# A change to a kernel

A Trainium2 kernel in Tile. Each change is traced through the code before it is run; then its result is given, and at the end why.

## The inputs

From the reference program:

~~~python
D_MODEL = 1024
BATCH = 1
SEQ = 256
DEPTH = 2
DEC_BATCH = 1
DEC_SEQ = 32
PAST_LEN = 512
CHUNK = 64
N_META = 16
H_RET = 4
DK_RET = D_MODEL // 8
DV_RET = 2 * DK_RET
H_SB = 8
D_SB = D_MODEL // 8
Q_BLOCK = 128
POOL_WINDOWS = (2, 4, 8, 16)
N_POOL_GROUPS = 4
D_POOL = D_MODEL
DG_POOL = D_POOL // N_POOL_GROUPS
POOL_BUF = max(POOL_WINDOWS) - 1
N_BRANCH = 3
D_BRANCH = D_MODEL
D_FF = ((8 * D_MODEL // 3 + 127) // 128) * 128
ROPE_BASE = 10000.0
LN_EPS = 1e-5
ALPHA = (2 * DEPTH) ** 0.25
BETA = (8 * DEPTH) ** -0.25
IN_SPLITS = (H_RET * DK_RET, H_RET * DK_RET, H_RET * DV_RET, H_RET * DV_RET,
             H_SB * D_SB, H_SB * D_SB, H_SB * D_SB, D_POOL, N_BRANCH * D_MODEL)
D_IN = sum(IN_SPLITS)
kernel_name = 'hybrid_retention_stickbreak_pool_stream'
_drawn_inputs = setup_inputs
def setup_inputs(seed: int = 0) -> dict:
    key = jax.random.key(seed)
    ks = jax.random.split(key, 20)
    f32 = jnp.float32
    nrm = lambda k, shape: jax.random.normal(k, shape, f32)
    return {
        'x_prompt': nrm(ks[0], (BATCH, SEQ, D_MODEL)),
        'x_sample': nrm(ks[1], (DEC_BATCH, DEC_SEQ, D_MODEL)),
        'cache_sb_k': nrm(ks[2], (DEPTH, DEC_BATCH, PAST_LEN, H_SB, D_SB)),
        'cache_sb_v': nrm(ks[3], (DEPTH, DEC_BATCH, PAST_LEN, H_SB, D_SB)),
        'state_ret': 0.5 * nrm(ks[4], (DEPTH, DEC_BATCH, H_RET, DK_RET, DV_RET)),
        'state_pool': nrm(ks[5], (DEPTH, DEC_BATCH, POOL_BUF, D_POOL)),
        'meta_tokens': nrm(ks[6], (N_META, D_MODEL)),
        'w_in': nrm(ks[7], (DEPTH, D_MODEL, D_IN)) * D_MODEL ** -0.5,
        'ret_norm_g': 1.0 + 0.1 * nrm(ks[8], (DEPTH, H_RET, DV_RET)),
        'pool_mix_w': nrm(ks[9], (DEPTH, N_POOL_GROUPS, DG_POOL, DG_POOL)) * DG_POOL ** -0.5,
        'pool_scale': 1.0 + 0.1 * nrm(ks[10], (DEPTH, D_POOL)),
        'w_branch': nrm(ks[11], (DEPTH, N_BRANCH, D_BRANCH, D_MODEL)) * (D_BRANCH ** -0.5 * BETA),
        'w_out': nrm(ks[12], (DEPTH, D_MODEL, D_MODEL)) * (D_MODEL ** -0.5 * BETA),
        'ffn1_up': nrm(ks[13], (DEPTH, D_MODEL, 2 * D_FF)) * D_MODEL ** -0.5,
        'ffn1_down': nrm(ks[14], (DEPTH, D_FF, D_MODEL)) * (D_FF ** -0.5 * BETA),
        'ffn2_up': nrm(ks[15], (DEPTH, D_MODEL, 2 * D_FF)) * D_MODEL ** -0.5,
        'ffn2_down': nrm(ks[16], (DEPTH, D_FF, D_MODEL)) * (D_FF ** -0.5 * BETA),
        'ln_g': 1.0 + 0.1 * nrm(ks[17], (DEPTH, 3, D_MODEL)),
        'ln_b': 0.02 * nrm(ks[18], (DEPTH, 3, D_MODEL)),
    }
def setup_inputs(seed=0):
    import zlib
    import numpy as np
    out = dict(_drawn_inputs(seed))
    spreads = {}
    factors = {'cache_sb_k': 7.931,
     'cache_sb_v': 3.026,
     'state_pool': 3.698,
     'ret_norm_g': 6.93,
     'pool_scale': 4.793}
    for name, (base, spread) in spreads.items():
        noise = np.random.default_rng([zlib.crc32(name.encode()), seed]).standard_normal(out[name].shape)
        drawn = base * np.exp(spread * noise) if base else spread * noise
        out[name] = jnp.asarray(drawn.astype(out[name].dtype))
    for name, factor in factors.items():
        out[name] = (out[name] * factor).astype(out[name].dtype)
    return out
~~~

## The kernel

This version passes the check below. Parts that the changes do not touch are left out, as marked.

~~~python
import math
from contextlib import ExitStack
import numpy as np
import concourse.bass as bass
import concourse.tile as tile
from concourse import mybir
from concourse._compat import with_exitstack
F32 = mybir.dt.float32
F32R = mybir.dt.float32r
AF = mybir.ActivationFunctionType
ALU = mybir.AluOpType
D = 1024
KD = 8
SEQ = 256
DEPTH = 2
SMP = 32
PAST = 512
META = 16
MP = META + SEQ
T = MP + SMP
HR = 4
DV = 256
HS = 8
POOLB = 15
DFF = 2816
KF = DFF // 128
EPS = 1e-5
# ... lines 28 to 33 stand in the diff
NT_W = 8
def weight_tiles(l):
    out = []
    def chunk(name, pre, ks, n):
        for k in ks:
            out.append((name, pre, k, n))
    for j in range(KF):
        chunk("ffn1_up", (l,), range(KD), j)
        chunk("ffn1_up", (l,), range(KD), KF + j)
    for n in range(KD):
        chunk("ffn1_down", (l,), range(KF), n)
    for g in range(2):
        for base in (32, 40, 24):
            for i in range(4):
                chunk("w_in", (l,), range(KD), base + 4 * g + i)
    for n in range(24):
        chunk("w_in", (l,), range(KD), n)
    for n in range(KD):
        chunk("w_in", (l,), range(KD), 64 + n)
        chunk("w_branch", (l, 1), range(KD), n)
    for n in POOL_ORDER:
        chunk("w_in", (l,), range(KD), 48 + n)
    for n in range(KD):
        chunk("w_in", (l,), range(KD), 56 + n)
        chunk("w_branch", (l, 0), range(KD), n)
    for g in POOL_GROUPS:
        for n in range(2):
            chunk("pool_mix_w", (l, g), range(2), n)
    for n in range(KD):
        chunk("w_in", (l,), range(KD), 72 + n)
        chunk("w_branch", (l, 2), range(KD), n)
    for n in range(KD):
        chunk("w_out", (l,), range(KD), n)
    for j in range(KF):
        chunk("ffn2_up", (l,), range(KD), j)
        chunk("ffn2_up", (l,), range(KD), KF + j)
    for n in range(KD):
        chunk("ffn2_down", (l,), range(KF), n)
    return out
POOL_GROUPS = (3, 2, 1, 0)
POOL_ORDER = tuple(2 * g + i for g in POOL_GROUPS for i in range(2))
# ... lines 75 to 81 stand in the diff
    d1 = np.zeros((128, 416), np.float32)
    d1[:, 16:144] = 1 - low
    d1[:, 288:416] = 1 - low
    t["d1p"] = d1
    r = np.arange(128) % 32
    c = np.arange(32)
    vn = (c[None, :] < r[:, None]).astype(np.float32)
    cm = np.arange(16)
    vm = ((cm[None, :] < r[:, None]) & (r[:, None] < 16)).astype(np.float32)
    vis = np.concatenate([vn, vm], 1)
    t["vis"] = vis
    d1s = np.zeros((128, 560), np.float32)
    d1s[:, 512:] = 1 - vis
    t["d1s"] = d1s
    half = 64
    inv = np.float32(10000.0) ** (-np.arange(half, dtype=np.float32) / np.float32(half))
    pos = np.concatenate([np.arange(MP), META + PAST + np.arange(SMP)]).astype(np.float32)
    ang = (inv[:, None].astype(np.float32) * pos[None, :]).astype(np.float32)
    cos = np.cos(ang).astype(np.float32)
    sin = np.sin(ang).astype(np.float32)
    cos2 = np.concatenate([cos, cos], 0)
    sin2 = np.concatenate([sin, -sin], 0)
    t["rot"] = np.stack([cos2, sin2, cos2 * np.float32(SCALE), sin2 * np.float32(SCALE)], 1)
    lg = np.log1p(-np.exp(np.linspace(math.log(1.0 / 32), math.log(1.0 / 512), HR)))
    dec = np.zeros((128, HR, MP), np.float32)
    decc = np.zeros((128, HR, 48), np.float32)
    qsc = np.zeros((128, HR, SMP), np.float32)
    ksc = np.zeros((128, HR, 4), np.float32)
    m = np.arange(128)
    for h in range(HR):
        dl = np.arange(MP)[None, :] - m[:, None]
        dec[:, h] = np.where(dl >= 0, np.exp(lg[h] * np.maximum(dl, 0)), 0)
        dc = np.arange(48)[None, :] - np.arange(48)[:, None]
        same = (np.arange(48)[None, :] < 16) == (np.arange(48)[:, None] < 16)
        decc[:48, h] = np.where((dc >= 0) & same, np.exp(lg[h] * np.maximum(dc, 0)), 0)
        qsc[:, h] = np.exp(lg[h] * (np.arange(SMP) + 1.0))[None, :]
        ksc[:, h, 0] = np.exp(lg[h] * (MP - 1.0 - m))
        ksc[:, h, 1] = np.exp(lg[h] * (MP - 1.0 - 128 - m))
        ksc[:16, h, 2] = np.exp(lg[h] * (15.0 - np.arange(16)))
        ksc[16:48, h, 3] = np.exp(lg[h] * (31.0 - np.arange(32)))
    t["dec"], t["decc"], t["qsc"], t["ksc"] = dec, decc, qsc, ksc
    corr = np.ones((128, 4, 16), np.float32)
    for g in range(4):
        w = 2 ** (g + 1)
        corr[:, g] = (w / np.minimum(np.arange(16) + 1, w))[None, :]
    t["corr"] = corr
    t["eps"] = np.stack([np.full(128, EPS_S), np.full(128, EPS)], 1).astype(np.float32)
    return t, [float(np.exp(lg[h] * 32.0)) for h in range(HR)]
TABLES, GAMMA32 = tables()
TAB_OFF = {}
_o = 0
for _k, _v in TABLES.items():
# ... lines 134 to 140 stand in the diff
    nc = tc.nc
    PSUM = bass.MemoryType.PSUM
    const = ctx.enter_context(tc.tile_pool(name="const", bufs=1))
    quad = ctx.enter_context(tc.tile_pool(name="quad", bufs=21))
    wraw = ctx.enter_context(tc.tile_pool(name="wraw", bufs=3))
    whl = ctx.enter_context(tc.tile_pool(name="whl", bufs=4))
    tmp = ctx.enter_context(tc.tile_pool(name="tmp", bufs=2))
    psd = ctx.enter_context(tc.tile_pool(name="psd", bufs=3, space=PSUM))
# ... lines 149 to 155 stand in the diff
        return ([newquad(f"{name}h{i}", F32R) for i in range(2)],
                [newquad(f"{name}l{i}", F32R) for i in range(2)])
    def t304(name):
        return tmp.tile([128, T], F32, tag="t", name=name, bufs=NT_T)
    def t560(name):
        return tmp.tile([128, 560], F32, tag="w", name=name, bufs=NT_W)
    def pa():
        return psa.tile([128, 512], F32, tag="a", name="pa")
    def tt(e, out, a, b, op):
        e.tensor_tensor(out=out, in0=a, in1=b, op=op)
    def stt(e, out, a, s, b, op0, op1):
        e.scalar_tensor_tensor(out=out, in0=a, scalar=s, in1=b, op0=op0, op1=op1)
    def act(out, in_, f=AF.Copy, **kw):
        A.activation(out, in_, f, **kw)
    tab = const.tile([128, TAB_W], F32, name="tab")
    vec = const.tile([128, VEC_W], F32, name="vec")
    def TB(k):
        o, s = TAB_OFF[k]
        ap = tab[:, o:o + int(np.prod(s))]
        if len(s) == 2:
            ap = ap.rearrange("p (a b) -> p a b", a=s[0])
        return ap
    ident = TB("ident")
    ntiles = wts.shape[0] * TPD
    raws, blocks = {}, {}
    state = {"raw": 0, "blk": 0, "pos": 0}
    def fetch(i):
        if i < wts.shape[0]:
            r = wraw.tile([128, TPD * 128], F32, tag="raw", name="raw")
            SP.dma_start(out=r, in_=wts[i])
            raws[i] = r
    def prep(b):
        if b * TPB >= ntiles:
            return
        r = raws[b * TPB // TPD]
        o = (b * TPB % TPD) * 128
        src = r[:, o:o + TPB * 128]
        hi = whl.tile([128, TPB * 128], F32R, tag="hi", name="whi")
        lo = whl.tile([128, TPB * 128], F32R, tag="lo", name="wlo")
        act(hi, src)
        tt(V, lo, src, hi.bitcast(F32), ALU.subtract)
        blocks[b] = (hi, lo)
        if (b + 1) * TPB % TPD == 0:
            raws.pop(b * TPB // TPD)
            fetch(b * TPB // TPD + 3)
    AHEAD = 3
    def wtile():
        p = state["pos"]
        state["pos"] += 1
        b = p // TPB
        while state["blk"] <= b + AHEAD:
            prep(state["blk"])
            state["blk"] += 1
        if b - 1 in blocks:
            del blocks[b - 1]
        hi, lo = blocks[b]
        o = (p % TPB) * 128
        return hi[:, o:o + 128], lo[:, o:o + 128]
    side = []
    def pump(n=2):
        for g in list(side[:n]):
            try:
                next(g)
            except StopIteration:
                side.remove(g)
    def drain():
        while side:
            pump(2)
# ... lines 224 to 244 stand in the diff
    def hl_list(hl, n):
        return [(hl[0][k // 4][:, k % 4], hl[1][k // 4][:, k % 4]) for k in range(n)]
# ... lines 247 to 344 stand in the diff
        for i in range(2):
            SP.dma_start(out=kc[i].rearrange("p a b -> p (a b)")[:, 0:1024], in_=kc_d[l, 2 * g + i])
            SP.dma_start(out=vc[i].rearrange("p a b -> p (a b)")[:, 0:1024], in_=vc_d[l, 2 * g + i])
        return kc, vc
    def flat(q):
        return q.rearrange("p a b -> p (a b)")
    def vt_of(vt, i):
        return flat(vt[i // 2])[:, (i % 2) * 512:(i % 2) * 512 + 512]
    def v_transposes(vs, i, vt):
        p = pa()
        src = vs[:, i]
        PE.transpose(p[:, 0:128], src[:, 16:144], ident)
        PE.transpose(p[:, 128:256], src[:, 144:272], ident)
        PE.transpose(p[0:32, 256:384], src[:, 0:32], ident)
        PE.transpose(p[0:32, 384:512], src[:, 272:304], ident)
        o = vt_of(vt, i)
        act(o[:, 0:256], p[:, 0:256])
        V.tensor_copy(o[0:32, 256:512], p[0:32, 256:512])
    def sb_sample(c0, ks, qs, kc, vc, vt, oh, ol):
        meta = c0 == 0
        W = 560 if meta else 544
        pz, pn = pa(), pa()
        for i in range(4):
            PE.matmul(pz[32 * i:32 * i + 32, :], qs[:, i, 272:304],
                      flat(kc[i // 2])[:, (i % 2) * 512:(i % 2) * 512 + 512], start=True, stop=True)
        for i in range(4):
            PE.matmul(pn[32 * i:32 * i + 32, 0:32], qs[:, i, 272:304], ks[:, i, 272:304], start=True, stop=True)
            if meta:
                PE.matmul(pn[32 * i:32 * i + 32, 32:48], qs[:, i, 0:32], ks[:, i, 0:16], start=True, stop=True)
        X = t560("X")
        Y = t560("Y")
        act(X[:, 0:512], pz, AF.Sigmoid, scale=-SCALE)
        act(X[:, 512:W], pn[:, 0:W - 512], AF.Sigmoid, scale=-SCALE)
        act(Y[:, 0:512], pz, AF.Sigmoid, scale=SCALE)
        act(Y[:, 512:W], pn[:, 0:W - 512], AF.Sigmoid, scale=SCALE)
        tt(G, Y[:, 512:W], Y[:, 512:W], TB("vis")[:, 0:W - 512], ALU.mult)
        rev = lambda a: a[:, W - 1::-1]
        V.tensor_tensor_scan(out=rev(X), data0=rev(X), data1=rev(TB("d1s")), initial=1.0,
                             op0=ALU.mult, op1=ALU.max)
        tt(V, Y[:, 0:W - 1], Y[:, 0:W - 1], X[:, 1:W], ALU.mult)
        yield
        p = pa()
        p2 = pa()
        for k in range(4):
            PE.transpose(p[:, k * 128:k * 128 + 128], Y[:, k * 128:k * 128 + 128], ident)
        PE.transpose(p2[0:32, 0:128], Y[:, 512:544], ident)
        if meta:
            PE.transpose(p2[0:16, 128:256], Y[:, 544:560], ident)
        wt = t560("swt")[:, 0:512]
        wn = t304("swn")
        act(wt, p)
        V.tensor_copy(wn[0:32, 0:128], p2[0:32, 0:128])
        if meta:
            V.tensor_copy(wn[0:16, 128:256], p2[0:16, 128:256])
        yield
        po = pa()
        pov = po[:, 0:192].rearrange("p (a b) -> p a b", a=4)
        for i in range(4):
# ... lines 403 to 407 left out
            v = vt_of(vt, i)
# ... lines 409 to 412 left out
            if i == 1:
                yield
        split(oh[:, :, 272:304], ol[:, :, 272:304], pov[:, :, 0:32])
        if meta:
            split(oh[:, :, 0:16], ol[:, :, 0:16], pov[:, :, 32:48])
    def sb_prompt(ks, qs, vt, i, oh, ol):
        pz = pa()
        PE.matmul(pz[:, 0:144], qs[:, i, 16:144], ks[:, i, 0:144], start=True, stop=True)
        PE.matmul(pz[:, 144:416], qs[:, i, 144:272], ks[:, i, 0:272], start=True, stop=True)
# ... lines 422 to 424 left out
        act(X[:, 0:W], pz[:, 0:W], AF.Sigmoid, scale=-SCALE)
        act(Y[:, 0:W], pz[:, 0:W], AF.Sigmoid, scale=SCALE)
        for o in (16, 288):
            tt(G, Y[:, o:o + 128], Y[:, o:o + 128], TB("low"), ALU.mult)
        rev = lambda a: a[:, W - 1::-1]
        V.tensor_tensor_scan(out=rev(X), data0=rev(X), data1=rev(TB("d1p")), initial=1.0,
                             op0=ALU.mult, op1=ALU.max)
        tt(V, Y[:, 0:W - 1], Y[:, 0:W - 1], X[:, 1:W], ALU.mult)
        yield
        p, p2 = pa(), pa()
# ... lines 435 to 437 left out
        PE.transpose(p2[0:16, 0:128], Y[:, 0:16], ident)
        PE.transpose(p2[0:16, 128:256], Y[:, 144:160], ident)
        wt = t560("wt")[:, 0:384]
        wm = t304("wm")[:, 0:256]
        act(wt, p[:, 0:384])
        V.tensor_copy(wm[0:16, :], p2[0:16, 0:256])
        yield
        po = pa()
        v = vt_of(vt, i)
# ... lines 447 to 449 left out
        split(oh[:, i, 16:272], ol[:, i, 16:272], po[:, 0:256])
    def rotary(dst, ps, c0, o):
        c = slice(c0, T)
        cos, sin = TB("rot")[:, o, c], TB("rot")[:, o + 1, c]
        t = t304("rt")
        tt(V, dst[:, c], ps[:, c], cos, ALU.mult)
        tt(V, t[0:64, c], ps[64:128, c], sin[64:128], ALU.mult)
        tt(V, t[64:128, c], ps[0:64, c], sin[0:64], ALU.mult)
        tt(G, dst[:, c], dst[:, c], t[:, c], ALU.add)
    def vr_transposes(vr, j, vt):
        p = pa()
        src = vr[j // 4][:, j % 4]
        PE.transpose(p[:, 0:128], src[:, 0:128], ident)
        PE.transpose(p[:, 128:256], src[:, 128:256], ident)
        PE.transpose(p[0:48, 256:384], src[:, 256:304], ident)
        o = flat(vt[j // 2])[:, 0:768].rearrange("p (a b) -> p a b", a=3)[:, :, (j % 2) * 128:(j % 2) * 128 + 128]
        act(o[:, 0:2], p[:, 0:256].rearrange("p (a b) -> p a b", a=2))
        V.tensor_copy(o[0:48, 2], p[0:48, 256:384])
    def ret_head(l, c0, h, qr, kr, vt, s0, od, var):
        vth = flat(vt[h])[:, 0:768].rearrange("p (a b) -> p a b", a=3)
        p = pa()
# ... lines 471 to 475 left out
        dec = TB("dec")[:, h]
        tt(V, at[:, c0:272], p[:, c0:272], dec[:, c0:272], ALU.mult)
        tt(V, at[:, 272:416], p[:, 272:416], dec[:, 0:144], ALU.mult)
        tt(V, at[0:48, 416:464], p[0:48, 416:464], TB("decc")[0:48, h], ALU.mult)
        qd = tmp.tile([128, SMP], F32, tag="qd", name="qd")
        tt(G, qd, q[:, 272:304], TB("qsc")[:, h], ALU.mult)
        yield
        pk = pa()
# ... lines 484 to 487 left out
        sc = TB("ksc")[:, h]
        V.tensor_scalar(out=kt[:, 0:128], in0=pk[:, 0:128], scalar1=sc[:, 0:1], scalar2=None, op0=ALU.mult)
        V.tensor_scalar(out=kt[:, 128:256], in0=pk[:, 128:256], scalar1=sc[:, 1:2], scalar2=None, op0=ALU.mult)
        V.tensor_scalar(out=kt[0:48, 256:384], in0=pk[0:48, 256:384], scalar1=sc[0:48, 2:3], scalar2=None, op0=ALU.mult)
        V.tensor_scalar(out=kt[0:48, 384:512], in0=pk[0:48, 256:384], scalar1=sc[0:48, 3:4], scalar2=None, op0=ALU.mult)
        o = od[h // 2]
        for e in range(2):
            po = pa()
            s = slice(128 * e, 128 * e + 128)
            PE.matmul(po[:, c0:272], vth[:, 0, s], at[:, c0:272], start=True, stop=False)
            PE.matmul(po[:, 272:304], flat(s0)[:, h * 256 + 128 * e:h * 256 + 128 * e + 128], qd,
                      start=False, stop=False)
            PE.matmul(po[:, 128:272], vth[:, 1, s], at[:, 272:416], start=False, stop=False)
            PE.matmul(po[:, 256:304], vth[0:48, 2, s], at[0:48, 416:464], start=False, stop=True)
            act(o[:, 2 * (h % 2) + e, c0:T], po[:, c0:T])
        c = slice(c0, T)
        o0, o1 = o[:, 2 * (h % 2), c], o[:, 2 * (h % 2) + 1, c]
        sm = t304("rsm")
        tt(V, sm[:, c], o0, o1, ALU.add)
        yield
        pst = pa()
        PE.matmul(pst[:, 0:256], kt[:, 0:128], vth[:, 0], start=True, stop=False)
        PE.matmul(pst[:, 0:256], kt[:, 128:256], vth[:, 1], start=False, stop=False)
        PE.matmul(pst[:, 0:256], kt[0:16, 256:384], vth[0:16, 2], start=False, stop=True)
        PE.matmul(pst[:, 256:512], kt[0:48, 384:512], vth[0:48, 2], start=True, stop=True)
        st = t560("st")[:, 0:512]
        act(st[:, 0:256], pst[:, 0:256])
        stt(V, st[:, 256:512], flat(s0)[:, h * 256:h * 256 + 256], GAMMA32[h], pst[:, 256:512],
            ALU.mult, ALU.add)
        G.dma_start(out=ret_d[l, h], in_=st)
        pm = pa()
        PE.matmul(pm[:, c], TB("ones")[:, 2], sm[:, c], start=True, stop=True)
        tt(V, o0, o0, pm[:, c], ALU.subtract)
        tt(V, o1, o1, pm[:, c], ALU.subtract)
        s0q, s1q = t304("sq"), t304("sq")
        act(s0q[:, c], o0, AF.Square)
        act(s1q[:, c], o1, AF.Square)
        tt(G, s0q[:, c], s0q[:, c], s1q[:, c], ALU.add)
        yield
        pv = pa()
        PE.matmul(pv[:, c], TB("ones")[:, 2], s0q[:, c], start=True, stop=True)
# ... lines 529 to 552 stand in the diff
        w = 2 ** (g + 1)
        u = t560("pu")
        G.memset(u[:, 0:16], 0.0)
        act(u[:, 16:288], ps[:, 0:272])
        act(u[:, 304:336], ps[:, 272:304])
        G.tensor_copy(u[:, 288:304], sp[:, n])
        G.tensor_copy(np_[:, 0, n], u[:, 273:288])
        G.tensor_copy(np_[:, 1, n], u[:, 321:336])
        a = t560("pw0")
        b = t560("pw1")
        src, dsts, st = u, [a, b], 1
        lo = 0
        for k in range(g + 1):
            d = dsts[k % 2]
            lo2 = lo + st
            tt(G, d[:, lo2:336], src[:, lo2:336], src[:, lo2 - st:336 - st], ALU.add)
            src, st, lo = d, st * 2, lo2
# ... lines 570 to 584 stand in the diff
            m = mix[n // 4][:, n % 4, c]
            if b == 1:
                tt(V, m, gt[:, c], pp[:, c], ALU.mult)
            else:
                tt(V, gt[:, c], gt[:, c], pp[:, c], ALU.mult)
                tt(G, m, m, gt[:, c], ALU.add)
            if mhl is not None:
                split(mhl[0][n // 4][:, n % 4, c], mhl[1][n // 4][:, n % 4, c], m)
    with tc.manual_schedule():
# ... lines 594 to 639 stand in the diff
            for i in range(HR):
                rotary(kr[:, i], dense(xs, 0), 0, 2)
            vr = pair("vr")
            vtr = []
            s0 = newquad("s0")
# ... lines 645 to 651 stand in the diff
                    vr_transposes(vr, j - 1, vtr)
            gs = pair("gs")
            for j in range(KD):
                p = dense(xs, c0)
                if j == 0:
                    vr_transposes(vr, KD - 1, vtr)
                sg = t304("sg")
                act(sg[:, c], p[:, c], AF.Sigmoid)
                rg = vec[:, VEC_RG + l * 8 + j:VEC_RG + l * 8 + j + 1]
                stt(V, gs[j // 4][:, j % 4, c], p[:, c], rg, sg[:, c], ALU.mult, ALU.mult)
            drain()
            od = pair("od")
            var = newquad("var")
# ... lines 665 to 671 stand in the diff
            side.append(ret_finish(c0, od, var, gs, rh, rl))
            sp = tmp.tile([128, 8, 16], F32, tag="spool", name="spool", bufs=1)
            SP.dma_start(out=sp, in_=sp_d[l])
            np_ = tmp.tile([128, 2, 8, POOLB], F32, tag="npool", name="npool", bufs=1)
            ph, plo = pair_r("pl")
            for n in POOL_ORDER:
                p = dense(xs, 0)
# ... lines 679 to 685 stand in the diff
                       for k in range(2)]
                for i in range(2):
                    n = 2 * g + i
                    p = dense(ps2, c0)
                    s = vec[:, VEC_PS + l * 8 + n:VEC_PS + l * 8 + n + 1]
                    hi, lo = oph[n // 4][:, n % 4, c], opl[n // 4][:, n % 4, c]
# ... lines 692 to 712 stand in the diff
    a = {k: np.asarray(v) for k, v in inputs.items()}
    x = np.concatenate([a["meta_tokens"], a["x_prompt"][0], a["x_sample"][0]], 0)
    xT = x.T.reshape(2, 4, 128, T).transpose(0, 2, 1, 3)
    tiles = [t for l in range(DEPTH) for t in weight_tiles(l)]
    wts = np.empty((len(tiles) // TPD, 128, TPD, 128), np.float32)
    for i, (name, pre, k, n) in enumerate(tiles):
        wts[i // TPD, :, i % TPD] = a[name][pre][k * 128:k * 128 + 128, n * 128:n * 128 + 128]
    wts = wts.reshape(len(tiles) // TPD, 128, TPD * 128)
    kc = a["cache_sb_k"][:, 0].reshape(DEPTH, PAST, 4, 2, 128).transpose(0, 2, 4, 3, 1).reshape(DEPTH, 4, 128, 1024)
    vc = (a["cache_sb_v"][:, 0].reshape(DEPTH, 4, 128, 4, 2, 128).transpose(0, 3, 2, 4, 1, 5)
          .reshape(DEPTH, 4, 128, 1024))
# ... lines 724 to 730 stand in the diff
    arrays = {"in_" + k: np.ascontiguousarray(v, dtype=v.dtype) for k, v in arrays.items()}
    outs = {"out_y": (2, 128, 4, T - META), "out_kv": (DEPTH, 2, 2, 128, 4, T),
            "out_ret": (DEPTH, HR, 128, 512), "out_pool": (DEPTH, 128, 2, 8, POOLB)}
    nc = bacc.Bacc("TRN2", target_bir_lowering=False, num_devices=1)
    args = [nc.dram_tensor(k, v.shape, mybir.dt.from_np(v.dtype), kind="ExternalInput").ap()
            for k, v in arrays.items()]
    args += [nc.dram_tensor(k, s, F32, kind="ExternalOutput").ap() for k, s in outs.items()]
    with tile.TileContext(nc) as tc:
        trunk(tc, *args)
    r = run_bass_kernel_spmd(nc, [arrays], core_ids=[0]).results[0]
    y = r["out_y"].transpose(3, 0, 2, 1).reshape(T - META, D)
    kv = r["out_kv"].transpose(1, 0, 5, 2, 4, 3).reshape(2, DEPTH, 1, T, HS, 128)
    ret = r["out_ret"].reshape(DEPTH, 1, HR, 128, 2, DV)
    pool = r["out_pool"].transpose(2, 0, 4, 3, 1).reshape(2, DEPTH, 1, POOLB, D)
    return tuple(np.ascontiguousarray(v) for v in (
        y[None, :SEQ], y[None, SEQ:], kv[0][:, :, :MP], kv[1][:, :, :MP], ret[..., 0, :], pool[0],
        kv[0][:, :, MP:], kv[1][:, :, MP:], ret[..., 1, :], pool[1]))
~~~

## The check

Each version is built for the chip and then run in the instruction-level simulator with its race detector on. The run must end, and the outputs must be finite and agree with the reference within bounds. A version can fail by a data race, a semaphore race, a deadlock, NaN or inf, wrong values, a read of memory that it has not written, or a refusal by the build. The simulator fills memory that was never written with NaN and refuses most reads of bytes that still belong to an earlier tile. Tile gives a tile its slot at its first write; tiles of one tag take their slots in the order in which the code first writes them, while other ready work may be reordered; a deadlock over slots is found when the kernel is built. The race detector takes semaphore waits and drains, with what follows from them, as order. Queue order serves between TensorE's matmuls and transposes, except in the row-tile case below; on another engine it does not order a compute instruction's write after an earlier compute instruction's read, whatever the distance. It also counts as data races, when nothing orders them, two engines on one PSUM bank and 32-partition quadrant, reads included; two matmuls from different row tiles of one tiling mode into one bank and quadrant; and two Pool instructions in which different Q7 cores both read or both write the same 16 partitions, the cores being counted from each operand's start partition. A wait on an engine's compute instruction covers its earlier compute instructions. Most reads of SBUF or PSUM bytes last written under another tensor's name are refused, padding included.

## Change 1, to the kernel above

~~~diff
--- before.py
+++ after.py
@@ -28,6 +28,8 @@
 ALPHA = (2 * DEPTH) ** 0.25
 EPS_S = EPS / (ALPHA * ALPHA)
 SCALE = 128.0 ** -0.5
+TW = T + 2
+UCHUNKS = 10
 TPD = 16
 TPB = 8
 NT_T = 11
@@ -75,7 +77,7 @@
 def tables():
     t = {}
     t["ident"] = np.eye(128, dtype=np.float32)
-    t["ones"] = np.stack([np.full((128, 128), v, np.float32) for v in (1.0 / 768, 1.0 / 1024, 1.0 / 256)], 1)
+    t["ones"] = np.stack([np.full((128, 128), v, np.float32) for v in (1.0 / 512, 1.0 / 1024, 1.0 / 256)], 1)
     i = np.arange(128)
     low = (i[None, :] < i[:, None]).astype(np.float32)
     t["low"] = low
@@ -134,7 +136,7 @@
     TAB_OFF[_k] = (_o, _v.shape[1:])
     _o += int(np.prod(_v.shape[1:]))
 TAB_W = _o
-VEC_LN_G, VEC_LN_B, VEC_RG, VEC_PS = 0, 48, 96, 112
+VEC_RG, VEC_PS = 96, 112
 VEC_W = 128
 @with_exitstack
 def trunk(ctx, tc, xT, wts, kc_d, vc_d, s0_d, sp_d, vec_d, tab_d, y_d, kv_d, ret_d, pool_d):
@@ -149,7 +151,7 @@
     psa = ctx.enter_context(tc.tile_pool(name="psa", bufs=5, space=PSUM))
     V, A, G, PE, SP = nc.vector, nc.scalar, nc.gpsimd, nc.tensor, nc.sync
     def newquad(name, dt=F32):
-        return quad.tile([128, 4, T], dt, tag="q", name=name)
+        return quad.tile([128, 4, TW], dt, tag="q", name=name)
     def pair(name):
         return [newquad(f"{name}{i}") for i in range(2)]
     def pair_r(name):
@@ -224,21 +226,25 @@
     later = []
     def defer(n, fn):
         later.append([n, fn])
+    def flush_later():
+        for e in list(later):
+            later.remove(e)
+            e[1]()
     def tick():
         for e in list(later):
             e[0] -= 1
             if e[0] <= 0:
                 later.remove(e)
                 e[1]()
-    def dense(xs, c0, nside=2):
-        ps = psd.tile([128, 512], F32, tag="d", name="pd")
+    def dense(xs, c0, c1=T, pool=None, nside=2):
+        ps = pa() if pool == "a" else psd.tile([128, 512], F32, tag="d", name="pd")
         n = len(xs)
-        o = ps[:, c0:T]
+        o = ps[:, c0:c1]
         for k, (xh, xl) in enumerate(xs):
             wh, wl = wtile()
-            PE.matmul(o, wh, xh[:, c0:T], start=(k == 0), stop=False)
-            PE.matmul(o, wh, xl[:, c0:T], start=False, stop=False)
-            PE.matmul(o, wl, xh[:, c0:T], start=False, stop=(k == n - 1))
+            PE.matmul(o, wh, xh[:, c0:c1], start=(k == 0), stop=False)
+            PE.matmul(o, wh, xl[:, c0:c1], start=False, stop=False)
+            PE.matmul(o, wl, xh[:, c0:c1], start=False, stop=(k == n - 1))
         pump(nside)
         tick()
         return ps
@@ -247,98 +253,177 @@
     def split(hi, lo, src, e=None):
         act(hi, src)
         tt(e or V, lo, src, hi.bitcast(F32), ALU.subtract)
-    def rstd(var, eps_i, n):
-        y = t304("rs_y")[:, 0:n]
-        t = t304("rs_t")[:, 0:n]
-        e = (EPS_S, EPS)[eps_i]
+    def rstd0(y, var, eps_i):
         act(y, var, AF.Ln, bias=TB("eps")[:, eps_i:eps_i + 1])
         act(y, y, AF.Exp, scale=-0.5)
+    def rstd1(y, t, var, eps_i):
         tt(V, t, y, y, ALU.mult)
-        stt(V, t, var, e, t, ALU.add, ALU.mult)
+        stt(V, t, var, (EPS_S, EPS)[eps_i], t, ALU.add, ALU.mult)
         V.tensor_scalar(out=t, in0=t, scalar1=-0.5, scalar2=1.5, op0=ALU.mult, op1=ALU.add)
         tt(V, y, y, t, ALU.mult)
-        return y
+    def copy_to(dst, x, b):
+        if b is None:
+            act(dst, x)
+        else:
+            act(dst, x, AF.Identity, bias=b)
+    def sigmoid_to(dst, x, b):
+        if b is None:
+            act(dst, x, AF.Sigmoid)
+        else:
+            act(dst, x, AF.Sigmoid, bias=b)
+    def mul_to(dst, x, b, y):
+        if b is None:
+            tt(V, dst, y, x, ALU.mult)
+        else:
+            stt(V, dst, x, b, y, ALU.add, ALU.mult)
     class Norm:
-        def __init__(self, h, c0):
-            self.h, self.c0 = h, c0
-            self.s = t304("lns")
-            self.q = t304("lnq")
+        def __init__(self, h, c0, gi, final=False):
+            self.h, self.c0, self.gi, self.final = h, c0, gi, final
+            self.c = slice(c0, T)
+            self.gb = vec[:, gi * 16:gi * 16 + 16].rearrange("p (n t) -> p n t", t=2)
+            self.s, self.q, self.ready, self.todo = t304("lns"), t304("lnq"), False, 0
+            self.pending, self.used = [], 0
+            if not final:
+                self.un = pair_r("un")
+                for i in range(2):
+                    gb = self.gb[:, 4 * i:4 * i + 4]
+                    hi, lo = self.un[0][i][:, :, T:TW], self.un[1][i][:, :, T:TW]
+                    act(hi, gb)
+                    tt(V, lo, gb, hi.bitcast(F32), ALU.subtract)
+        def r(self, n):
+            return self.h[n // 4][:, n % 4, self.c]
         def chunk(self, n):
-            h, c0 = self.h, self.c0
-            c = slice(c0, T)
-            r = h[n // 4][:, n % 4, c]
-            s = self.s[:, c]
+            c = self.c
             if n == 1:
-                tt(G, s, h[0][:, 0, c], r, ALU.add)
-            elif 1 < n <= 5:
-                tt(G, s, s, r, ALU.add)
-            if n == 5:
+                tt(G, self.s[:, c], self.r(0), self.r(1), ALU.add)
+            elif n in (2, 3):
+                tt(G, self.s[:, c], self.s[:, c], self.r(n), ALU.add)
+            elif n == 4:
                 p = pa()
-                PE.matmul(p[:, c], TB("ones")[:, 0], s, start=True, stop=True)
+                PE.matmul(p[:, c], TB("ones")[:, 0], self.s[:, c], start=True, stop=True)
                 self.piv = t304("lnp")
                 act(self.piv[:, c], p[:, c])
-                for i in range(6):
-                    self.centre(i)
-            elif n > 5:
-                self.centre(n)
+            for _ in range((0, 0, 0, 0, 2, 3, 2, 1)[n]):
+                self.centre(self.todo)
+                self.todo += 1
         def centre(self, n):
-            c = slice(self.c0, T)
-            r = self.h[n // 4][:, n % 4, c]
+            c, r = self.c, self.r(n)
+            late = V if n >= 6 else G
             tt(V, r, r, self.piv[:, c], ALU.subtract)
-            sq = t304("sq")
+            if not self.final:
+                hi, lo = self.un[0][n // 4][:, n % 4, c], self.un[1][n // 4][:, n % 4, c]
+                g = self.gb[:, n, 0:1]
+                act(hi, r, AF.Copy, scale=g)
+                stt(V, lo, r, g, hi.bitcast(F32), ALU.mult, ALU.subtract)
             if n == 0:
                 act(self.q[:, c], r, AF.Square)
                 G.tensor_copy(self.s[:, c], r)
             else:
+                sq = t304("sq")
                 act(sq[:, c], r, AF.Square)
                 tt(G, self.s[:, c], self.s[:, c], r, ALU.add)
-                tt(V if n == 7 else G, self.q[:, c], self.q[:, c], sq[:, c], ALU.add)
-        def finish(self, gi, hl):
-            h, c0 = self.h, self.c0
-            c = slice(c0, T)
-            w = T - c0
+                tt(late, self.q[:, c], self.q[:, c], sq[:, c], ALU.add)
+        def stats(self):
+            c = self.c
             p1, p2 = pa(), pa()
             PE.matmul(p1[:, c], TB("ones")[:, 1], self.s[:, c], start=True, stop=True)
             PE.matmul(p2[:, c], TB("ones")[:, 1], self.q[:, c], start=True, stop=True)
-            m = t304("lnm")
-            v = t304("lnv")
-            act(m[:, c], p1[:, c])
-            tt(V, v[:, c], m[:, c], m[:, c], ALU.mult)
-            tt(V, v[:, c], p2[:, c], v[:, c], ALU.subtract)
-            rs = rstd(v[:, c], 0, w)
+            self.m, self.nm, self.var = t304("lnm"), t304("lnn"), t304("lnv")
+            m, v = self.m[:, c], self.var[:, c]
+            act(m, p1[:, c])
+            tt(V, v, m, m, ALU.mult)
+            tt(V, v, p2[:, c], v, ALU.subtract)
+            self.rs, self.rt = t304("rs_y"), t304("rs_t")
+            rstd0(self.rs[:, c], v, 0)
+            act(self.nm[:, c], p1[:, c], AF.Copy, scale=-1.0)
+        def run(self):
+            c = self.c
+            self.stats()
+            yield
+            yield
+            rstd1(self.rs[:, c], self.rt[:, c], self.var[:, c], 0)
+            self.ready = True
+            self.hl = pair_r("hn")
+            yield
             for n in range(KD):
-                r = h[n // 4][:, n % 4, c]
-                tt(V, r, r, m[:, c], ALU.subtract)
-                tt(V, r, r, rs, ALU.mult)
-                g = vec[:, VEC_LN_G + gi * 8 + n:VEC_LN_G + gi * 8 + n + 1]
-                b = vec[:, VEC_LN_B + gi * 8 + n:VEC_LN_B + gi * 8 + n + 1]
-                act(r, r, AF.Identity, scale=g, bias=b)
-                if hl is not None:
-                    split(hl[0][n // 4][:, n % 4, c], hl[1][n // 4][:, n % 4, c], r)
-    def ffn(h, hl, gi, c0, last):
+                e = V if n % 4 == 3 else G
+                self.scale(n, e)
+                if n % 2:
+                    yield
+                hi, lo = self.hl[0][n // 4][:, n % 4, c], self.hl[1][n // 4][:, n % 4, c]
+                if n:
+                    self.split(n - 1)
+            self.split(KD - 1)
+        def scale(self, n, e):
+            r = self.r(n)
+            tt(e, r, r, self.m[:, self.c], ALU.subtract)
+            tt(e, r, r, self.rs[:, self.c], ALU.mult)
+            act(r, r, AF.Identity, scale=self.gb[:, n, 0:1], bias=self.gb[:, n, 1:2])
+        def split(self, n):
+            split(self.hl[0][n // 4][:, n % 4, self.c], self.hl[1][n // 4][:, n % 4, self.c], self.r(n))
+        def value(self, ps, c0):
+            c = slice(c0, T)
+            cc = tmp.tile([128, 2], F32, tag="cc", name="cc", bufs=4)
+            V.tensor_copy(cc, ps[:, T:TW])
+            t = t304("un")
+            stt(V, t[:, c], self.nm[:, c], cc[:, 0:1], ps[:, c], ALU.mult, ALU.add)
+            tt(G, t[:, c], t[:, c], self.rs[:, c], ALU.mult)
+            return t, cc[:, 1:2]
+        def dense(self, c0, epi):
+            i = self.used
+            self.used += 1
+            if i >= UCHUNKS:
+                ps = dense(hl_list(self.hl, KD), c0)
+                epi(ps, None)
+                return
+            if i == 0:
+                self.gen = self.run()
+                side.insert(0, self.gen)
+            ps = dense(hl_list(self.un, KD), c0, TW, pool="a" if i in (3, 4, 5) else None)
+            self.pending.append((ps, c0, epi))
+            if i == UCHUNKS - 1:
+                while self.gen in side:
+                    pump(1)
+            k = 0
+            while self.ready and self.pending and (k < 2 or i == UCHUNKS - 1):
+                p, o, e = self.pending.pop(0)
+                e(*self.value(p, o))
+                k += 1
+    class Plain:
+        def __init__(self, hl):
+            self.hl = hl
+        def dense(self, c0, epi):
+            epi(dense(hl_list(self.hl, KD), c0), None)
+    def ffn(h, src, gi, c0, final):
         c = slice(c0, T)
         nq = (KF + 3) // 4
         sh = [newquad(f"sh{i}", F32R) for i in range(nq)]
         sl = [newquad(f"sl{i}", F32R) for i in range(nq)]
-        xs = hl_list(hl, KD)
+        def gate(box):
+            def epi(x, b):
+                sg = t304("sg")
+                sigmoid_to(sg[:, c], x[:, c], b)
+                mul_to(sg[:, c], x[:, c], b, sg[:, c])
+                box.append(sg)
+            return epi
+        def up(box, j):
+            def epi(x, b):
+                sg = box.pop()
+                mul_to(sg[:, c], x[:, c], b, sg[:, c])
+                split(sh[j // 4][:, j % 4, c], sl[j // 4][:, j % 4, c], sg[:, c], G if b is None else V)
+            return epi
         for j in range(KF):
-            pg = dense(xs, c0)
-            sg = t304("sg")
-            act(sg[:, c], pg[:, c], AF.Sigmoid)
-            tt(V, sg[:, c], sg[:, c], pg[:, c], ALU.mult)
-            pu = dense(xs, c0)
-            tt(V, sg[:, c], sg[:, c], pu[:, c], ALU.mult)
-            split(sh[j // 4][:, j % 4, c], sl[j // 4][:, j % 4, c], sg[:, c], G)
+            box = []
+            src.dense(c0, gate(box))
+            src.dense(c0, up(box, j))
         ss = [(sh[k // 4][:, k % 4], sl[k // 4][:, k % 4]) for k in range(KF)]
-        nrm = Norm(h, c0)
+        nrm = Norm(h, c0, gi, final)
         for n in range(KD):
             pr = dense(ss, c0)
             r = h[n // 4][:, n % 4, c]
             stt(V, r, pr[:, c], 0.5 / ALPHA, r, ALU.mult, ALU.add)
             nrm.chunk(n)
-        nhl = None if last else pair_r("hn")
-        nrm.finish(gi, nhl)
-        return nhl
+        return nrm
     def sb_load(l, g):
         kc = [newquad("kc") for _ in range(2)]
         vc = [newquad("vc") for _ in range(2)]
@@ -529,24 +614,20 @@
         act(var[:, h, c], pv[:, c])
     def ret_finish(c0, od, var, gs, oh, ol):
         c = slice(c0, T)
-        w = T - c0
         y = newquad("rsy")
         t = newquad("rst")
-        vv, yy, t2 = var[:, :, c], y[:, :, c], t[:, :, c]
-        act(yy, vv, AF.Ln, bias=TB("eps")[:, 1:2])
-        act(yy, yy, AF.Exp, scale=-0.5)
-        tt(V, t2, yy, yy, ALU.mult)
-        stt(V, t2, vv, EPS, t2, ALU.add, ALU.mult)
-        V.tensor_scalar(out=t2, in0=t2, scalar1=-0.5, scalar2=1.5, op0=ALU.mult, op1=ALU.add)
-        tt(V, yy, yy, t2, ALU.mult)
+        rstd0(y[:, :, c], var[:, :, c], 1)
         yield
-        for j in range(KD):
-            o = od[j // 4][:, j % 4, c]
-            g = gs[j // 4][:, j % 4, c]
-            tt(G, g, g, y[:, j // 2, c], ALU.mult)
-            tt(V, o, o, g, ALU.mult)
-            split(oh[j // 4][:, j % 4, c], ol[j // 4][:, j % 4, c], o)
-            if j % 2:
+        for k in range(2):
+            b = slice(2 * k, 2 * k + 2)
+            rstd1(y[:, b, c], t[:, b, c], var[:, b, c], 1)
+            yield
+            for j in range(4 * k, 4 * k + 4):
+                o = od[j // 4][:, j % 4, c]
+                g = gs[j // 4][:, j % 4, c]
+                tt(V, o, o, y[:, j // 2, c], ALU.mult)
+                tt(V, o, o, g, ALU.mult)
+                split(oh[j // 4][:, j % 4, c], ol[j // 4][:, j % 4, c], o)
                 yield
     def pool_chunk(l, n, ps, sp, pl, ph, plo, np_, c0):
         g = n // 2
@@ -570,15 +651,17 @@
         if c0 == 0:
             tt(G, src[:, 16:32], src[:, 16:32], TB("corr")[:, g], ALU.mult)
         pd = t304("pd")
-        stt(V, pd[:, c0:272], src[:, 16 + c0:288], 1.0 / w, u[:, 16 + c0:288], ALU.mult, ALU.subtract)
-        stt(V, pd[:, 272:304], src[:, 304:336], 1.0 / w, u[:, 304:336], ALU.mult, ALU.subtract)
-        c = slice(c0, T)
-        split(ph[n // 4][:, n % 4, c], plo[n // 4][:, n % 4, c], pd[:, c], G)
+        def rest():
+            stt(V, pd[:, c0:272], src[:, 16 + c0:288], 1.0 / w, u[:, 16 + c0:288], ALU.mult, ALU.subtract)
+            stt(V, pd[:, 272:304], src[:, 304:336], 1.0 / w, u[:, 304:336], ALU.mult, ALU.subtract)
+            c = slice(c0, T)
+            split(ph[n // 4][:, n % 4, c], plo[n // 4][:, n % 4, c], pd[:, c])
+        defer(3, rest)
     def branch(b, hl, br, c0, mix, mhl):
         c = slice(c0, T)
-        xs, bs = hl_list(hl, KD), hl_list(br, KD)
+        bs = hl_list(br, KD)
         for n in range(KD):
-            pg = dense(xs, c0)
+            pg = dense(hl, c0)
             gt = t304("gt")
             act(gt[:, c], pg[:, c], AF.Sigmoid)
             pp = dense(bs, c0)
@@ -594,46 +677,55 @@
         fetch(0)
         h = pair("x")
         for i in range(2):
-            SP.dma_start(out=h[i], in_=xT[i])
+            SP.dma_start(out=h[i][:, :, 0:T], in_=xT[i])
         fetch(1)
         SP.dma_start(out=vec, in_=vec_d)
         fetch(2)
         SP.dma_start(out=tab, in_=tab_d)
         hl = pair_r("x")
         for n in range(KD):
-            split(hl[0][n // 4][:, n % 4], hl[1][n // 4][:, n % 4], h[n // 4][:, n % 4])
+            split(hl[0][n // 4][:, n % 4, 0:T], hl[1][n // 4][:, n % 4, 0:T], h[n // 4][:, n % 4, 0:T])
+        src = Plain(hl)
         for l in range(DEPTH):
             last = l == DEPTH - 1
             c0 = META if last else 0
             c = slice(c0, T)
-            hl = ffn(h, hl, l * 3, 0, False)
-            xs = hl_list(hl, KD)
-            xh = xs
+            nrm = ffn(h, src, l * 3, 0, False)
             oh, ol = [], []
             for g in range(2):
                 kc, vc = sb_load(l, g)
                 ks, vs, qs = newquad("ks"), newquad("vs"), newquad("qs")
+                vt = [newquad("vt") for _ in range(2)]
+                def k_epi(i, ks=ks, g=g):
+                    def epi(x, b):
+                        copy_to(ks[:, i, 0:T], x[:, 0:T], b)
+                        if i == 3:
+                            defer(3, lambda: SP.dma_start(out=kv_d[l, 0, g], in_=ks[:, :, 0:T]))
+                    return epi
+                def v_epi(i, vs=vs, vt=vt, g=g):
+                    def epi(x, b):
+                        copy_to(vs[:, i, 0:T], x[:, 0:T], b)
+                        defer(1, lambda: v_transposes(vs, i, vt))
+                        if i == 3:
+                            defer(3, lambda: SP.dma_start(out=kv_d[l, 1, g], in_=vs[:, :, 0:T]))
+                    return epi
+                def q_epi(i, qs=qs):
+                    def epi(x, b):
+                        copy_to(qs[:, i, c], x[:, c], b)
+                    return epi
                 for i in range(4):
-                    p = dense(xs, 0)
-                    act(ks[:, i], p[:, 0:T])
-                defer(3, lambda g=g, ks=ks: SP.dma_start(out=kv_d[l, 0, g], in_=ks))
-                vt = [newquad("vt") for _ in range(2)]
+                    nrm.dense(0, k_epi(i))
                 for i in range(4):
-                    p = dense(xs, 0)
-                    act(vs[:, i], p[:, 0:T])
-                    if i:
-                        v_transposes(vs, i - 1, vt)
-                defer(3, lambda g=g, vs=vs: SP.dma_start(out=kv_d[l, 1, g], in_=vs))
+                    nrm.dense(0, v_epi(i))
                 for i in range(4):
-                    p = dense(xs, c0)
-                    act(qs[:, i, c], p[:, c])
-                    if i == 0:
-                        v_transposes(vs, 3, vt)
+                    nrm.dense(c0, q_epi(i))
+                flush_later()
                 oh.append(newquad("oh", F32R))
                 ol.append(newquad("ol", F32R))
                 side.append(sb_sample(c0, ks, qs, kc, vc, vt, oh[g], ol[g]))
                 for i in range(4):
                     side.append(sb_prompt(ks, qs, vt, i, oh[g], ol[g]))
+            xs = hl_list(nrm.hl, KD)
             qr, kr = newquad("qr"), newquad("kr")
             for i in range(HR):
                 rotary(qr[:, i], dense(xs, c0), c0, 0)
@@ -645,7 +737,7 @@
             SP.dma_start(out=flat(s0)[:, 0:1024], in_=s0_d[l])
             for j in range(KD):
                 p = dense(xs, 0)
-                act(vr[j // 4][:, j % 4], p[:, 0:T])
+                act(vr[j // 4][:, j % 4, 0:T], p[:, 0:T])
                 if j % 2 == 0:
                     vtr.append(newquad("vtr"))
                 if j:
@@ -665,7 +757,7 @@
             for hh in range(HR):
                 side.append(ret_head(l, c0, hh, qr, kr, vtr, s0, od, var))
             mix = pair("mix")
-            branch(1, hl, (oh, ol), c0, mix, None)
+            branch(1, xs, (oh, ol), c0, mix, None)
             while len(side):
                 pump(2)
             rh, rl = pair_r("ro")
@@ -679,7 +771,7 @@
                 pool_chunk(l, n, p, sp, None, ph, plo, np_, c0)
             defer(4, lambda np_=np_: SP.dma_start(out=pool_d[l], in_=np_))
             drain()
-            branch(0, hl, (rh, rl), c0, mix, None)
+            branch(0, xs, (rh, rl), c0, mix, None)
             oph, opl = pair_r("op")
             for g in POOL_GROUPS:
                 ps2 = [(ph[(2 * g + k) // 4][:, (2 * g + k) % 4], plo[(2 * g + k) // 4][:, (2 * g + k) % 4])
@@ -692,21 +784,22 @@
                     act(hi, p[:, c], AF.Copy, scale=s)
                     stt(V, lo, p[:, c], s, hi.bitcast(F32), ALU.mult, ALU.subtract)
             mhl = pair_r("mx")
-            branch(2, hl, (oph, opl), c0, mix, mhl)
+            branch(2, xs, (oph, opl), c0, mix, mhl)
             ms = hl_list(mhl, KD)
-            nrm = Norm(h, c0)
+            nrm = Norm(h, c0, l * 3 + 1)
             for n in range(KD):
                 p = dense(ms, c0)
                 r = h[n // 4][:, n % 4, c]
                 stt(V, r, p[:, c], 1.0 / ALPHA, r, ALU.mult, ALU.add)
                 nrm.chunk(n)
-            hl = pair_r("h2")
-            nrm.finish(l * 3 + 1, hl)
-            hl = ffn(h, hl, l * 3 + 2, c0, last)
-        for e in later:
-            e[1]()
-        for i in range(2):
-            SP.dma_start(out=y_d[i], in_=h[i][:, :, META:T])
+            src = ffn(h, nrm, l * 3 + 2, c0, last)
+        flush_later()
+        src.stats()
+        rstd1(src.rs[:, c], src.rt[:, c], src.var[:, c], 0)
+        for n in (0, 2, 1, 3, 4, 6, 5, 7):
+            src.scale(n, G if n in (2, 6) else V)
+            if n in (3, 7):
+                SP.dma_start(out=y_d[n // 4], in_=h[n // 4][:, :, META:T])
 def kernel(**inputs):
     import concourse.bacc as bacc
     from concourse.bass_utils import run_bass_kernel_spmd
@@ -724,7 +817,8 @@
     s0 = a["state_ret"][:, 0].transpose(0, 2, 1, 3).reshape(DEPTH, 128, HR * DV)
     sp = np.zeros((DEPTH, 128, 8, 16), np.float32)
     sp[:, :, :, 1:] = a["state_pool"][:, 0].reshape(DEPTH, POOLB, 8, 128).transpose(0, 3, 2, 1)
-    vec = np.concatenate([a["ln_g"].reshape(48, 128).T, a["ln_b"].reshape(48, 128).T,
+    lngb = np.stack([a["ln_g"].reshape(48, 128).T, a["ln_b"].reshape(48, 128).T], 2).reshape(128, 96)
+    vec = np.concatenate([lngb,
                           a["ret_norm_g"].reshape(16, 128).T, a["pool_scale"].reshape(16, 128).T], 1)
     tab = np.concatenate([v.reshape(128, -1) for v in TABLES.values()], 1)
     arrays = {"xT": xT, "wts": wts, "kc": kc, "vc": vc, "s0": s0, "sp": sp, "vec": vec, "tab": tab}
~~~

### Trace

1. Hunks in order.
- Constants: `TW = T + 2` = 306, `UCHUNKS = 10`.
- `ones[:,0]`: 1/768 becomes 1/512.
- `VEC_LN_G/B` removed; `vec` columns 0..95 become (g, b) pairs.
- `newquad`: [128,4,306], tag "q", 21 slots.
- `flush_later`; `dense` gains `c1` and `pool` (psa tag "a" 5 banks, psd tag "d" 3 banks).
- `rstd0/rstd1`, bias helpers; `Norm` gains `un` quads, `run`, `value`, `dense`; `Plain`; `ffn` epilogues.
- `ret_finish`: two halves.
- `pool_chunk`: the tail `rest` is deferred by 3 ticks.
- `branch` takes a list.
- Main loop: `0:T` slices, deferred transposes, `flush_later`, final norm.
- Host: `lngb`.

2. Algebra. The pivot averages chunks 0..3, 4×128 = 512, matching 1/512. `un = g*r'` with r' = r − piv. Columns 304, 305 hold g and b, so `ps[:, T:TW]` = (Wᵀg, Wᵀb). `value` gives (ps − m·Wᵀg)·rs with bias Wᵀb, which equals Wᵀ(LN output). `lngb` column 2·(gi·8+n)+t matches `gb` at `gi*16`, "(n t)". The centre counts 2+3+2+1 = 8: n=4 centres 0,1; n=5 centres 2,3,4; n=6 centres 5,6; n=7 centres 7. Each chunk is written before it is centred. `G.tensor_copy(self.s, r)` follows the pivot matmul in program order, a tracked write-after-read. The mathematics holds.

3. Engine legality. `value`: `stt(V, ...)` has `nm` in SBUF and `ps` as its single PSUM tensor. `tt(G, t, t, rs)` is all SBUF. `mul_to` with a bias gets x = `t` in SBUF. `scale` on G touches `h`, `m`, `rs`, all SBUF. The matmul output ends at column 306 ≤ 512; float32r widths are 306 and 290. No GpSimd operand lies in PSUM.

4. Space. Quad growth is 4×2×4 = 32 B per slot, 672 B over 21; `cc` adds 4 small slots. The full total is not formed here.

5. Columns 304:306. Only `un` is read there, and `Norm.__init__` writes them for hi and lo. In the last layer the `un` of norm gi=4 is written on 16:304 and read with c0=16. Norm gi=3 has c0=0 and is read with c0 0 or 16. DMAs slice `0:T`. `flat()` users stay within 1024 of 1224 columns, written and read with the same flat offsets. No unwritten read here.

6. `Norm.dense` trips and PSUM. i=0 inserts `run`; its pump runs `stats`. i=1 passes the second yield. i=2 runs `rstd1`, sets `ready`; pending holds 0,1,2 and pops 0,1. The three psd banks hold i=0,1,2. i=3 (bank "a") pops 2,3. From i=4 each trip pops its own. i=6 returns to psd, all freed. In psa, p1, p2 are read inside `stats`. Gate precedes up since pending is FIFO. At i=9 `run` is pumped out before `hl` is read at i=10. The scale of `h` finishes before the residual update. No bank is over-subscribed.

7. Deferred `v_transposes`. Group 0: i=4..7 are v chunks, each deferred one tick, run in the next `dense`; the last runs at i=8. `flush_later` precedes `sb_sample`. The kv DMAs are deferred after the fourth epilogue's write. Ordered.

8. Tag "t" count, `NT_T = 11`. FFN following a norm, i=2: `s`, `q` are dead after `stats`, `piv` after centring; live are m, nm, var, rs, rt, `un` t, sg: 7, then 8 with the next t. In the attention part, group 1 has side generators adding `swn`, `wm`, while norm tiles die at i=9. During the pool loop `pd` is first written in `rest`, so it takes its slot late. Under 11.

9. Tag "q" count, 21 slots. ffn1 of layer 0 down phase: h 2, sh/sl 12, un 4 = 18 (x hl dead). Attention group 0: h 2, un 4, kc/vc 4, hn 4, ks, vs, qs 3, vt 2 = 19; `un` dies at i=9, then oh, ol. Group 1: h 2, hn 4, group 0's 9, oh/ol 2 = 17, plus kc/vc 4 = 21 at `sb_load`. `ks` of group 1 then needs a slot at the first epilogue, after one `dense` with only two pumps: `sb_sample` stage 1 and `sb_prompt` 0 stage 1. Group 0's `kc` pair is last read in `sb_sample` stage 1, freeing 2 slots, used by ks and later vs. `vc` frees at the third stage, in the third dense. Slots: ks takes one, vs (dense 5) one, vt two (denses 6 and 8), qs (dense 9) one: 5 needed against 4 freed plus group 0's quads. Side timing: each generator has 3 or 4 steps; sample ends at dense 4 or 5, prompt 0 at 3, prompt 1 runs 4..6, prompt 2 about 5..7, prompt 3 about 7..9. ks and qs of group 0 are last read at prompt 3 stage 1, before dense 9. It fits. FFN after a norm: h 2, un 4, hn 4, sh0/sl0, sh1/sl1 by j=4 = 14; afterwards h 2, hn 4, sh/sl 12 = 18; in the down phase hn is dead and un 4 arrives: 18. Within 21.

10. Deferred `rest` against tag "w", `NT_W = 8`. Chunk k's `u` and final `src` stay live until the tick three denses later. That tick runs inside `dense` k+3, before `pool_chunk` k+3 allocates. At the allocation of chunk k+3, chunks k+1, k+2, k+3 are present. Each holds `u` and the final `src`; the other buffer is dead after the G adds. Peak: 2+2+3 = 7 ≤ 8. For g=0 `b` is never written. `ret_finish` uses no "w" tile. The count closes with one spare.

11. Who writes `ph` before it is read? `POOL_ORDER` = 6,7,4,5,2,3,0,1. Rests for positions 5, 6, 7 (n=3, 0, 1) are pending after the loop; `drain()` does not tick, but `branch(0,...)` runs 16 denses, whose first three ticks fire them. The pool mix denses come later, so `ph/plo` are complete. The `np_` DMA is deferred by 4, after its writes.

12. `ret_finish` versus `branch(0)`: `drain()` exhausts it first. Quads during the pool loop: h 2, hn 4, mix 2, od 2, gs 2, var, rsy, rst 3, ro 4 = 19, with `pl` 4 more giving 23. Timing decides it. `pl` is now first written in `rest`: the tick of dense 3 writes n=6 (ph[1], plo[1]), and the tick of dense 7 writes n=2 (ph[0], plo[0]). `ret_finish` advances one step per dense: dense 0 `rstd0`, 1 `rstd1` half 0, 2..5 j=0..3, 6 `rstd1` half 1, 7 j=4. At dense 3: h 2, hn 4, mix 2, od 2, gs 2, var/y/t 3, ro[0] pair 2, pl 2 = 19. After dense 5 od[0], gs[0] die; after 6 var, t die: 15. Dense 7 adds ro[1] pair and pl[0] pair: 19. It fits.

13. Final norm: `stats`, `rstd1`, then scale order 0,2,1,3 completes h[0] before its DMA at n=3, and 4,6,5,7 completes h[1] before n=7. `flush_later` sits before. The layer-1 ffn1 consumes `src` with c0=0, whose norm gi=2 has c0=0.

14. Weighing. No printed line gives a certain fault. The riskiest new access is the read of `un` columns `T:TW` by the widened matmuls, closed by `act(hi, gb)` and the `lo` subtraction in `__init__`. Remaining risks are slot pressure on tags "q" and "w" and the unformed SBUF total; attention lines left out are unchanged. The forecast is a pass.

Verdict before the run: it passes the check (chance of passing: 66 in 100).

### Result

The version passed the check.

## Why change 1 passed

A near version read memory that it had not written, or went out of bounds:

~~~text
RuntimeError: Attempt to read data for psum tensor pd_12068 (id: 386) accessed memory that's potentially conflicting with
  - pd_11770 (line 240, id: 377)
~~~

From that version to this one:

~~~diff
--- before.py
+++ after.py
@@ -362,6 +362,6 @@
         def split(self, n):
             split(self.hl[0][n // 4][:, n % 4, self.c], self.hl[1][n // 4][:, n % 4, self.c], self.r(n))
-        def value(self, ps):
-            c = self.c
+        def value(self, ps, c0):
+            c = slice(c0, T)
             cc = tmp.tile([128, 2], F32, tag="cc", name="cc", bufs=4)
             V.tensor_copy(cc, ps[:, T:TW])
@@ -381,5 +381,5 @@
                 side.insert(0, self.gen)
             ps = dense(hl_list(self.un, KD), c0, TW, pool="a" if i in (3, 4, 5) else None)
-            self.pending.append((ps, epi))
+            self.pending.append((ps, c0, epi))
             if i == UCHUNKS - 1:
                 while self.gen in side:
@@ -387,6 +387,6 @@
             k = 0
             while self.ready and self.pending and (k < 2 or i == UCHUNKS - 1):
-                p, e = self.pending.pop(0)
-                e(*self.value(p))
+                p, o, e = self.pending.pop(0)
+                e(*self.value(p, o))
                 k += 1
     class Plain:
~~~

The weak place is the PSUM read in `Norm.value`, where the norm's column range and the matmul's range can differ. The rule comes from the code: `dense` writes only `o = ps[:, c0:c1]`. In the last layer `c0 = META` = 16, but the norm comes from `ffn(h, src, l * 3, 0, False)`, so its `self.c` is 0:304. Group 0 issues four k, four v and four q calls, so the first two `nrm.dense(c0, q_epi(i))` calls are trips 8 and 9, below `UCHUNKS`. They write columns 16:306 of a psd tile and go through `value`.

The passing version stores `(ps, c0, epi)` and sets `c = slice(c0, T)`, so it reads 16:304, inside what was written.

The near version used `c = self.c` and read `ps[:, c]` from column 0. Columns 0:16 still belonged to an earlier `pd` tile in that slot, which matches the message: `pd_12068` read memory conflicting with `pd_11770`. The message does not name the reading instruction; it is likely the `stt` in `value` on trip 8. `q_epi` copies only 16:304, so on a chip the stale columns would likely be discarded (not run).

The trace in hindsight. The pass was reached without testing the place the near version broke. Step 5 noted "Norm gi=3 has c0=0 and is read with c0 0 or 16" but checked only `un`, not that `value` reads `ps` over the same `c0`; step 14 named columns `T:TW` as riskiest.

Step 12's sum stands: 19 less od[0], gs[0], var and t is 15, and the ro[1] and pl[0] pairs bring it back to 19. Step 9 is false in at least two places. It counts `oh` and `ol` in "21 at `sb_load`", but a tile takes its slot at its first write, and the generators that write these two have only been appended to `side` by then, so the count there is at most 19. It also lets all of `vc` free at the third stage, but the loop in `sb_sample` yields at `if i == 1`, so the reads for i = 2 and 3 come in the fourth stage. Neither slip changes the verdict.

Step 4 left the SBUF total open; steps 8 and 9 rested partly on left-out attention lines and estimated generator timing. The build settles space and slot doubts.

To carry over. When a deferred epilogue reads a PSUM tile through an object that has its own column range, check that the range read is the one passed to the matmul that wrote that tile, on every call where the two start columns differ.
